# A change to a kernel

A Trainium2 kernel in raw Bass. Each change is traced through the code before it is run; then its result is given, and at the end why.

## The inputs

From the reference program:

~~~python
D_MODEL = 1024
BATCH = 1
SEQ = 512
DEPTH = 1
SSD_EXPAND = 2
D_INNER = SSD_EXPAND * D_MODEL
SSD_HEAD_DIM = 64
SSD_HEADS = D_INNER // SSD_HEAD_DIM
SSD_GROUPS = 8
SSD_STATE = 128
SSD_CONV = 5
SSD_CHUNK = 128
CONV_DIM = D_INNER + 2 * SSD_GROUPS * SSD_STATE
ATTN_HEAD_DIM = 64
ATTN_Q_HEADS = D_MODEL // ATTN_HEAD_DIM
ATTN_KV_HEADS = 4
ATTN_WIDTH = ATTN_Q_HEADS * ATTN_HEAD_DIM
KV_WIDTH = ATTN_KV_HEADS * ATTN_HEAD_DIM
WINDOW = 128
BLOCK = 128
N_BUCKETS = 32
MAX_DISTANCE = 128
D_FF = 4 * D_MODEL
EPS = 1e-6
IN_SPLITS = (D_INNER, CONV_DIM, 2 * SSD_HEADS, ATTN_WIDTH, KV_WIDTH, KV_WIDTH, 2 * D_MODEL)
N_IN = sum(IN_SPLITS)
N_MEM = 256
MIX_WIDTH = D_MODEL
M_HEADS = 4
M_WIDTH = MIX_WIDTH // 2
M_DV = M_WIDTH // M_HEADS
M_DK = M_DV // 2
CONV_K = 4
CHUNK = 64
F_BIAS_LO = 3.0
F_BIAS_HI = 6.0
A_HEADS = 4
A_DV = 128
A_WIDTH = A_HEADS * A_DV
Q_LORA = 256
KV_LORA = 128
NOPE_DIM = 128
ROPE_DIM = 64
A_QK = NOPE_DIM + ROPE_DIM
ROPE_THETA = 10000.0
X_HEADS = 4
def setup_inputs(seed=0):
    out = dict(first_inputs(seed))
    for name, value in second_inputs(seed + 1).items():
        if name != "x":
            out[name + "_2"] = value
    return out
def setup_inputs(seed=0):
    import zlib
    import numpy as np
    out = dict(_drawn_inputs(seed))
    spreads = {}
    factors = {'d_skip': 2.787,
     'attn_sink': 8.0,
     'norm_mix_g_2': 4.614,
     'conv_b_2': 7.895,
     'b_igate_2': 64.0,
     'm_out_g_2': 8.0,
     'cq_norm_g_2': 8.0,
     'ckv_norm_g_2': 6.325,
     'qk_norm_q_2': 8.0,
     'qk_norm_k_2': 8.0,
     'a_out_g_2': 7.409,
     'norm_x_g_2': 8.0,
     'norm_mem_g_2': 8.0,
     'xq_norm_g_2': 8.0,
     'xk_norm_g_2': 8.0,
     'norm_ffn_g_2': 4.51}
    for name, (base, spread) in spreads.items():
        noise = np.random.default_rng([zlib.crc32(name.encode()), seed]).standard_normal(out[name].shape)
        drawn = base * np.exp(spread * noise) if base else spread * noise
        out[name] = __import__('jax').numpy.asarray(drawn.astype(out[name].dtype))
    for name, factor in factors.items():
        out[name] = (out[name] * factor).astype(out[name].dtype)
    return out
~~~

## The kernel

This version passes the check below. Parts that the changes do not touch are left out, as marked.

~~~python
from contextlib import ExitStack
import numpy as np
import concourse.bass as bass
from concourse import mybir
F32 = mybir.dt.float32
F32R = mybir.dt.float32r
I32 = mybir.dt.int32
ALU = mybir.AluOpType
ACT = mybir.ActivationFunctionType
AX = mybir.AxisListType
P = 128
S = 512
T = S // P
# ... lines 14 to 17 left out
D_INNER, GROUPS, STATE, HEADS, HD = 2048, 8, 128, 32, 64
R = HEADS // GROUPS
# ... lines 20 to 30 left out
M_HEADS, M_DV, M_DK = 4, 128, 64
# ... lines 32 to 40 left out
def build_program(nc, io, out):
    ctx = ExitStack()
    with ctx:
# ... lines 44 to 52 left out
        one = sb("one", [P, 1])
        lstat = sb("latent_stats", [P, 64])
        ident = sb("ident", [P, P])
# ... lines 56 to 62 left out
        with nc.sbuf_tensor("h_free_hi", [P, DB, S], F32), nc.sbuf_tensor("h_free_lo", [P, DB, S], F32) as h_free_lo:
# ... lines 64 to 66 left out
        with nc.sbuf_tensor("a_free_hi", [P, 16, S], F32) as a_free_hi, nc.sbuf_tensor("a_free_lo", [P, 16, S], F32) as a_free_lo:
# ... lines 68 to 71 left out
        with nc.sbuf_tensor("arena_rounded", [P, ARENA], F32R) as arena_rounded:
            pass
        arena = sb("arena", [P, ARENA])
        banks = [ctx.enter_context(nc.psum_tensor(f"bank{i}", [P, 512], F32)) for i in range(8)]
# ... lines 76 to 79 left out
        with nc.sbuf_tensor("moving_free", [P, 2 * T - 1, S], F32) as moving_free:
            pass
        moving = sb("decay_moving", [P, 2 * T - 1, S], F32R)
# ... lines 83 to 86 left out
        def A(off, n):
            return arena[:, off:off + n]
# ... lines 89 to 258 left out
        L_gate_m = [Linear(1, DB, 256, [0, 128], column_panels(w_in2, 1024, 1))]
# ... lines 260 to 274 left out
        acc_free = sem("acc_free")
# ... lines 276 to 386 left out
        def pe_panel_tokens(pe, L, i, j0, X, only=None, width=None, between=None, between_k=0):
            xh, xl = X
            slot = (L.p0 + j0) % 2
            width = width or L.w
            for j in range(T // 2):
                if only is not None and j != only:
                    continue
                blk = L.b0 + i * L.nb + j
                pe.wait_ge(acc_free, blk - 3)
                for t in range(2):
                    tok = slice((2 * j + t) * P, (2 * j + t + 1) * P)
                    for k in range(L.kb):
                        if t and between and k == between_k:
                            between()
                        if j == t == 0:
                            wait_quarter(pe, L, i, k)
                        wh, wl = (w[:, slot, k * width:(k + 1) * width] for w in (w_hi, w_lo))
                        for n, (a, b) in enumerate(((xh, wh), (xl, wh), (xh, wl))):
                            mm = pe.matmul(banks[blk % 4][:, t * width:(t + 1) * width], a[:, k, tok], b,
                                           start=(k == 0 and n == 0), stop=(k == L.kb - 1 and n == 2))
                mm.then_inc(acc_ready, 1)
# ... lines 408 to 421 left out
        def preload(act, func):
            if preloads["n"]:
                act.wait_ge(warmed, preloads["n"])
            preloads["n"] += 1
            act.activation(warm[:], one[:], func).then_inc(warmed, 1)
        h_x = (h_hi, h_lo)
# ... lines 428 to 492 left out
        nx_sq, nx_acc, nx_sum, nx_root, nx_hi, nx_lo, nx_add = (sem(f"nx_{k}") for k in ("sq", "acc", "sum", "root", "hi", "lo", "add"))
# ... lines 494 to 573 left out
        def seam_piece_dve(dve, n, j):
            high, low = SEAM_MEM if j < 4 else SEAM_W
            dve.wait_ge(mem_hi, 8 * n + j + 1)
            dve.tensor_tensor(low[:, j % 4, :], SEAM_RING[n][j % 2][:], high[:, j % 4, :].bitcast(F32), ALU.subtract).then_inc(mem_lo, 1)
# ... lines 578 to 639 left out
        def unscaled_dve(dve, gain, b, dst=h_x, src=None):
# ... lines 641 to 643 left out
            dve.scalar_tensor_tensor(dst[1][:, b, :], src, colv(gain, b), dst[0][:, b, :].bitcast(F32), ALU.mult, ALU.subtract).then_inc(nx_lo, 1)
# ... lines 645 to 803 left out
        CHD = A(o, 256).rearrange("p (n d h) -> p n d h", n=T, d=2); o += 256
# ... lines 805 to 835 left out
        def dt_stage_act(act):
# ... lines 837 to 840 left out
            act.activation(tmps[7][:, 0:64], colv("a_log", 0, 64), ACT.Exp).then_inc(dt_act, 1)
            act.wait_ge(dt_dve, 1)
            act.activation(tmps[2], tmps[1], ACT.Exp).then_inc(dt_act, 1)
# ... lines 844 to 852 left out
            act.activation(OUTD, banks[5][:, 0:256], ACT.Exp).then_inc(dt_act, 1)
            act.activation(STW, banks[5][:, 256:512], ACT.Exp).then_inc(dt_act, 1)
# ... lines 855 to 908 left out
        def sums_set_pool(pool):
            plus, zero = (c.unsqueeze(2).broadcast_to([P, 2, S]) for c in (one[:], cmask[:, 0:1]))
            pool.tensor_tensor(a_lo[:, 12:14, :], zero, plus, ALU.subtract).then_inc(cs_set, 1)
# ... lines 912 to 928 left out
        def still_pool(pool, g, c):
# ... lines 930 to 933 left out
            for d in range(2):
                pool.tensor_tensor(STILL[g % 2][d], CS_S[d].bitcast(F32), PICK_G[:, g:g + 1].broadcast_to([P, S]), ALU.mult).then_inc(st_made, 1)
# ... lines 936 to 1036 left out
        def states_dve(dve, g):
            for n in range(3):
# ... lines 1039 to 1046 left out
                kept = CHD[:, n, :, g * R:(g + 1) * R].unsqueeze(3).broadcast_to([P, 2, R, HD])
# ... lines 1048 to 1089 left out
        def chunk_act(act, g, c):
# ... lines 1091 to 1094 left out
            act.activation(EX, banks[4][:], ACT.Exp).then_inc(df_exp, 1)
# ... lines 1096 to 1169 left out
        def gate_act(act, L, b, dst, c0):
            act.wait_ge(acc_ready, L.b0 + b + 1)
            act.activation(dst, acc(L, b), ACT.Sigmoid, bias=colv("b_gate", c0 + b)).then_inc(acc_free, 1)
# ... lines 1173 to 1176 left out
        def attn_sigmoid_act(act, b):
            act.activation(ATTN_GATE[b], ATTN_GATE[b], ACT.Sigmoid, bias=colv("b_gate", DB + b)).then_inc(gate_made, 1)
# ... lines 1179 to 1227 left out
        def split_low_dve(dve, panel):
            slot, half = panel % 2, slice(DB * P, DB * 2 * P)
            dve.wait_ge(high_by_act, HIGH_BY_ACT.index(panel) + 1)
            dve.tensor_tensor(w_lo[:, slot, half], raw[:, slot, half], w_hi[:, slot, half].bitcast(F32), ALU.subtract).then_inc(low_by_dve, 1)
# ... lines 1232 to 1397 left out
        def attn_act(act, units, mem, hooks=None):
            n0 = at_base["act"]
            at_base["act"] += len(units)
            def probs(u):
# ... lines 1402 to 1406 left out
                act.activation(L, L, ACT.Exp, scale=-1.0, bias=stat[:, s:s + 1], accum_out=stat[:, s + 1:s + 2]).then_inc(at_p, 1)
# ... lines 1408 to 1604 left out
        def window_v_dve(dve, g):
# ... lines 1606 to 1608 left out
            dve.tensor_tensor(VSTACK[g % 2][:, :, 64:128], acc(L, 1)[:, 0:256].rearrange("p (t f) -> p t f", t=T),
                              VSTACK[g % 2][:, :, 0:64].bitcast(F32), ALU.subtract).then_inc(acc_free, 1)
# ... lines 1611 to 1647 left out
        def window_attn_act(act, hooks):
            def probs(u):
# ... lines 1650 to 1653 left out
                act.activation(L, L, ACT.Exp, scale=-1.0, bias=stat[:, s:s + 1], accum_out=stat[:, s + 1:s + 2]).then_inc(at_p, 1)
# ... lines 1655 to 1689 left out
        def window_attn_dve(dve, hooks):
# ... lines 1691 to 1711 left out
            def low(u):
# ... lines 1713 to 1716 left out
                dve.tensor_tensor(PT_LO[v % 2][cut], turned[u % 2][:, 0:(k1 - k0) * P].rearrange("p (k q) -> p k q", q=P),
                                  PT_HI[v % 2][cut].bitcast(F32), ALU.subtract).then_inc(wa_lo, 1)
# ... lines 1719 to 1724 left out
            def out_low(v):
# ... lines 1726 to 1728 left out
                dve.tensor_tensor(a_lo[cut], PAIRS[v % 2], a_hi[cut].bitcast(F32), ALU.subtract).then_inc(wa_out, 1)
# ... lines 1730 to 1809 left out
        def mix_dve(dve):
            def low(b):
                dve.wait_ge(mix_hi, b + 1)
                dve.tensor_tensor(a_lo[:, b, :], YS[:, b, :], a_hi[:, b, :].bitcast(F32), ALU.subtract).then_inc(mix_lo, 1)
# ... lines 1814 to 1838 left out
        def mlp_pe(pe, k):
            for half in range(2):
                L1, L2 = L_mlp[k][half]
                if half:
                    pe_linear(pe, L1, h_x)
                else:
                    pe_panel_rows(pe, L1, 0, h_x, normed(("pre_mlp", "ffn")[k]), ready_high=normed_high(("pre_mlp", "ffn")[k]))
# ... lines 1846 to 1848 left out
                    with pe.Fori(0, L1.n // 2 - 1) as i:
                        for j in range(2):
                            pe_panel(pe, L1, i * 2 + (2 + j), j, h_x)
# ... lines 1852 to 1863 left out
        def mlp_act(act, k):
            for half in range(2):
# ... lines 1866 to 1882 left out
                if half == 1 and k == 0:
                    seam_load_act(act, 1)
                    preload(act, ACT.Sqrt)
# ... lines 1886 to 1892 left out
        def mlp_dve(dve, k):
            for half in range(2):
                L1, L2 = L_mlp[k][half]
                n0 = 32 * k + 16 * half
                def low(b):
                    dve.wait_ge(ml_hi, n0 + b + 1)
                    dve.tensor_tensor(a_lo[:, b, :], SQR[b % 2], a_hi[:, b, :].bitcast(F32), ALU.subtract).then_inc(ml_lo, 1)
# ... lines 1900 to 1925 left out
        def split_act(act, src, d, n=S):
            sp_n["act"] += 1
            act.activation(a_hi[:, d, 0:n], src, ACT.Copy).then_inc(sp_hi, 1)
        def split_dve(dve, src, d, n=S):
            sp_n["dve"] += 1
            dve.wait_ge(sp_hi, sp_n["dve"])
            dve.tensor_tensor(a_lo[:, d, 0:n], src, a_hi[:, d, 0:n].bitcast(F32), ALU.subtract).then_inc(sp_lo, 1)
        def flat(t, b0, n):
            return t[:, b0:b0 + n, :].rearrange("p b s -> p (b s)")
        QM = A(0, 1024).rearrange("p (b s) -> p b s", b=2)
        KM = A(1024, 1024).rearrange("p (b s) -> p b s", b=2)
        RING = [A(2048, 512), A(2560, 512)]
# ... lines 1938 to 1943 stand in the diff
        CONV_IN = [a_free_hi[:, b, :] for b in (13, 14, 5, 6)]
        HEAD_TOTAL, HEAD_SIZE = small[:, 48:52], small[:, 52:56]
        HEAD_INVERSE = [small[:, 56 + 4 * i:60 + 4 * i] for i in range(2)]
        GCOL = small[:, 72:88].rearrange("p (t h) -> p t h", t=T)
        NCOL = small[:, 88:104].rearrange("p (t h) -> p t h", t=T)
# ... lines 1949 to 1958 stand in the diff
        AK, BK = (w.rearrange("p (t f) -> p t f", t=T) for w in (A(4096, 256), a_free_hi[:, 4, 0:256]))
        CQT = A(7444, 1024).rearrange("p (t f) -> p t f", t=T)
        CKT = A(8468, T * LOW_W).rearrange("p (t f) -> p t f", t=T)
        GATES = CKT[:, :, IF_AT:LOW_W]
        KX = a_free_hi[:, 15, 0:256].rearrange("p (t f) -> p t f", t=T)
        KR2 = a_free_hi[:, 12, :].rearrange("p (t f) -> p t f", t=T)
        TURNED = [A(o, 256).rearrange("p (h f) -> p h f", h=A_HEADS) for o in (4096, 9492)]
        QT = [flat(t, 0, 3)[:, 768 * i:768 * (i + 1)] for t in (a_free_hi, a_free_lo) for i in range(2)]
        RT = [A(3072 + 256 * t, 256) for t in range(T)]
        KT = [RING[0], RING[1], a_free_lo[:, 3, :], a_free_hi[:, 15, :]]
        SQUARES = [a_free_hi[:, 3, :], a_free_hi[:, 12, :]]
        K_SQUARES = [a_free_hi[:, b, 256 * i:256 * (i + 1)].rearrange("p (h f) -> p h f", h=2) for b in (3, 12) for i in range(2)]
        VL = flat(a_free_lo, 11, 4).rearrange("p (h t f) -> p h t f", h=A_HEADS, t=T)
        QN, KN = a_free_hi[:, 4:8, :], a_free_lo[:, 4:8, :]
        QR, KR = a_free_hi[:, 13:15, :], [a_free_lo[:, 15, :], moving_free[:, 6, :]]
        OA = A(0, 2048).rearrange("p (t f) -> p t f", t=T)
        free6 = [t[:, b, :] for t in (a_free_hi, a_free_lo) for b in (8, 9, 10)]
        AMEM = free6[0:4], free6[4:6]
        MEMB = A(2048, 2048)
        ml = {k: sem("ms_" + k) for k in ("km", "rows", "rows_in", "conv", "uc", "qk", "act", "dve", "pe", "arg", "exp", "w", "num", "out", "sq", "inverse", "padded", "bc", "head", "ss", "root")}
        lt = {k: sem("lt_" + k) for k in ("ang", "sin", "table", "ss", "root", "inverse", "low", "kr", "red", "qn", "kn", "turn", "kept")}
        def rope_tables_dve(dve):
# ... lines 1981 to 1989 left out
            dve_link(dve.tensor_tensor(a.rearrange(t_f, t=T), pos.unsqueeze(2).broadcast_to([P, T, 32]),
                                       colv("inv", 0, 32).unsqueeze(1).broadcast_to([P, T, 32]), ALU.mult))
# ... lines 1992 to 2007 left out
        def rope_gains_pool(pool):
            pool.wait_ge(lt["sin"], 3)
            pool.wait_ge(gains_loaded, 32)
            for first, c_table, s_table in ((ROPE, AK, BK), (0, AQ, BQ)):
                g1, g2 = (m_ge[:, first + 32 * i:first + 32 * i + 32].unsqueeze(1).broadcast_to([P, T, 32]) for i in range(2))
# ... lines 2013 to 2025 left out
        def conv_dve2(dve):
# ... lines 2027 to 2029 left out
            for b in range(5):
                if b < 4:
# ... lines 2032 to 2035 left out
                    for k in range(CONV2 - 1):
# ... lines 2037 to 2041 left out
                        ins = dve.scalar_tensor_tensor(dst[:, sh:S], src[:, 0:S - sh], colv(f"conv2_w{k}", b), dst[:, sh:S], ALU.mult, ALU.add)
# ... lines 2043 to 2064 left out
        def gates_dve(dve):
# ... lines 2066 to 2078 left out
            dve.scalar_tensor_tensor(lf, f, 0.0, e, ALU.min, ALU.subtract).then_inc(ml["dve"], 1)
        def rows_sums_dve(dve):
            r2, r3, r4, r5 = ROW
            dve_link(dve.memset(DECAY_ROWS, 0.0))
            dve.wait_ge(ml["rows_in"], 1)
# ... lines 2084 to 2098 left out
        def gates_act(act):
# ... lines 2100 to 2103 left out
            act.activation(e, r2, ACT.Exp).then_inc(ml["act"], 1)
# ... lines 2105 to 2107 left out
        def tokens_act(act, L, i, dst, func=ACT.Copy, width=None, only=None):
            width = width or L.w
            for j in range(T // 2):
                if only is not None and j != only:
# ... lines 2112 to 2121 left out
        def cq_act(act, j):
            tokens_act(act, L_cq, 0, lambda t: CQT[:, t, :], only=j)
        def ckv_act(act, j):
            tokens_act(act, L_low, 0, lambda t: CKT[:, t, :], width=LOW_W, only=j)
        def low_rank_squares_act(act, parts):
            unused = flat(a_free_hi, 4, 4)
# ... lines 2128 to 2145 left out
        def low_rank_dve(dve):
# ... lines 2147 to 2149 left out
            dve_link(dve.tensor_tensor(KX, CKT[:, :, 128:192], lstat[:, 8:12].unsqueeze(2).broadcast_to([P, T, ROPE]), ALU.mult))
# ... lines 2151 to 2165 left out
        def q_sums_dve(dve, i):
# ... lines 2167 to 2169 left out
            sq = SQUARES[i % 2][:, 0:384].rearrange("p (h f) -> p h f", h=2)
            dve.tensor_reduce(lstat[:, c:c + 2], sq[:, :, 0:NOPE], AX.X, ALU.add)
            dve.tensor_reduce(lstat[:, c + 4:c + 6], sq[:, :, NOPE:A_QK], AX.X, ALU.add).then_inc(lt["red"], 1)
        def q_norm_dve(dve, t):
# ... lines 2174 to 2177 left out
            dve.tensor_tensor(q[:, :, 0:NOPE], q[:, :, 0:NOPE], lstat[:, c:c + 4].unsqueeze(2).broadcast_to([P, A_HEADS, NOPE]), ALU.mult)
            dve_link(dve.tensor_tensor(TURNED[0], q[:, :, NOPE:A_QK], lstat[:, c + 4:c + 8].unsqueeze(2).broadcast_to([P, A_HEADS, ROPE]), ALU.mult))
            tables = (w[:, t:t + 1, :].broadcast_to([P, A_HEADS, ROPE]) for w in (AQ, BQ))
# ... lines 2181 to 2196 left out
            act.activation(lstat[:, 44:60], lstat[:, 44:60], ACT.Sqrt, scale=1.0 / NOPE, bias=eps_col).then_inc(lt["root"], 1)
        def k_norm_dve(dve):
            dve.wait_ge(lt["root"], T + 2)
            dve_link(dve.reciprocal(lstat[:, 44:60], lstat[:, 44:60]))
            for t in range(T):
# ... lines 2202 to 2212 stand in the diff
            if f < 2:
                pe.wait_ge(lt["qn"], 2 * f + 2)
                parts = [(c * 256 + n * P, RT[2 * f + n][:, c * P:(c + 1) * P]) for c in range(2) for n in range(2)]
            elif f < 6:
                pe.wait_ge(lt["qn"], f - 1)
                parts = [(h * P, QT[f - 2][:, h * A_QK:h * A_QK + NOPE]) for h in range(A_HEADS)]
            else:
                pe.wait_ge(lt["kn"], f - 5)
                parts = [(h * P, KT[f - 6][:, h * P:(h + 1) * P]) for h in range(A_HEADS)]
            for c, part in parts:
                mm = pe.transpose(bank[:, c:c + P], part, ident[:])
            mm.then_inc(lt["turn"], 1)
        def turned_act(act, f):
            act.wait_ge(lt["turn"], f + 1)
            bank = turned_bank(f)
            if f < 2:
                first = 256 * f
                act.activation(QR[:, :, first:first + 256], bank[:].rearrange("p (c s) -> p c s", c=2), ACT.Copy).then_inc(lt["kept"], 1)
            else:
                dst, gain, t = (QN, "qn", f - 2) if f < 6 else (KN, "kn", f - 6)
                act.activation(dst[:, :, t * P:(t + 1) * P], bank[:].rearrange("p (h f) -> p h f", h=A_HEADS), ACT.Copy,
                               scale=colv(gain)).then_inc(lt["kept"], 1)
        def up_pe(pe, L, i, k0, width, first=0, c0=0):
# ... lines 2236 to 2239 left out
            for k in range(L.kb):
                c = c0 + (2 * k + j) * width
                wh, wl = (w[:, L.p0 % 2, c:c + width] for w in (w_hi, w_lo))
                for n, (a, b) in enumerate(((a_hi, wh), (a_lo, wh), (a_hi, wl))):
                    mm = pe.matmul(banks[blk % 4][:, 0:width], a[:, k0 + k, tok], b, start=(k == 0 and n == 0), stop=(k == L.kb - 1 and n == 2))
            mm.then_inc(acc_ready, 1)
        def query_key_pe(pe, L, c, h):
            blk, slot = head_block(h), L.p0 % 2
            pe.wait_ge(acc_free, blk - 3)
            for n, (a, b) in enumerate(((w_hi, a_hi), (w_hi, a_lo), (w_lo, a_hi))):
                mm = pe.matmul(banks[blk % 4][:], a[:, slot, c:c + P], b[:, h, :], start=(n == 0), stop=(n == 2))
            mm.then_inc(acc_ready, 1)
        def mlstm_pe(pe):
            pe_panel_rows(pe, L_u, 0, h_x, normed("mix2"), ready_high=normed_high("mix2"))
            pe.wait_ge(*seam_kept(1))
            pe_panel_with_root(pe, L_u, 1, 4)
            pe_panel_tokens(pe, L_cq, 0, 0, h_x)
            pe_panel_tokens(pe, L_va, 0, 0, h_x)
            pe_panel_tokens(pe, L_low, 0, 0, h_x, width=LOW_W)
# ... lines 2259 to 2265 left out
            pe_panel_tokens(pe, L_vb, 0, 0, h_x, only=0)
            pe_panel_tokens(pe, L_vb, 0, 0, h_x, only=1, between=query_features_pe, between_k=5)
# ... lines 2268 to 2272 left out
            for t in range(T):
                mm = pe.transpose(banks[7][:, t * P:(t + 1) * P], KR2[:, t, :], ident[:])
# ... lines 2275 to 2279 left out
            for bank, part in ((banks[5], GATE_PARTS[6]), (banks[6], GATES[:, :, 0:M_HEADS])):
                for t in range(T):
                    mm = pe.transpose(bank[0:M_HEADS, t * P:(t + 1) * P], part[:, t, :], ident[:])
            mm.then_inc(ml["rows"], 1)
            pe_panel_tokens(pe, L_gate_m[0], 0, 0, h_x)
# ... lines 2285 to 2287 left out
                up_pe(pe, L_ukv, i, 10, 512)
            pe.wait_ge(ml["rows_in"], 1)
            pe_panel_tokens(pe, L_gate_m[1], 0, 0, h_x, only=0)
            pe.wait_ge(ml["dve"], 4)
            for r, c in ((0, 0), (3, 16)):
# ... lines 2293 to 2313 stand in the diff
            pe.wait_ge(ml["padded"], h + 1)
            for bs in part:
                u = 4 * h + bs
                if u >= 2:
                    pe.wait_ge(ml["w"], u - 1)
                pe.matmul(QK_RING[u % 2][:, 0:S - bs * P], KM[:, h // 2, bs * P:(bs + 1) * P], Q_PADDED[:, h, bs * P:S],
# ... lines 2320 to 2339 stand in the diff
            dve.tensor_tensor(MDIAG[h % 2].rearrange(blocks, t=T), BC[h % 2][:].rearrange(blocks, t=T),
                              MMASK.unsqueeze(1).broadcast_to([P, T, P]), ALU.add).then_inc(ml["arg"], 1)
        def mlstm_exp_act(act, h):
            act.wait_ge(ml["arg"], h + 1)
            if h >= 3:
                act.wait_ge(ml["num"], 4 * (h - 2))
            for bs in range(T):
                n, g, E = S - bs * P, GCOL[:, bs, h:h + 1], EWS[h % 3][bs]
                ins = act.activation(E[:, 0:P], MDIAG[h % 2][:, bs * P:(bs + 1) * P], ACT.Exp, bias=g)
                if n > P:
                    ins = act.activation(E[:, P:n], BC[h % 2][:, (bs + 1) * P:S], ACT.Exp, bias=g)
                ins.then_inc(ml["exp"], 1)
        def mlstm_act(act):
# ... lines 2353 to 2360 left out
            for j in range(2):
                tokens_act(act, L_va, 0, lambda t: VM[:, t, 1:3, 0:128], only=j)
# ... lines 2363 to 2371 left out
            tokens_act(act, L_vb, 0, lambda t: VM[:, t, 3:5, 0:128], only=0)
            low_rank_scale_act(act)
            act_to_features(act, a_x, 8, 2, lambda b: colv("cq", b), T, banks[4:6])
            tokens_act(act, L_vb, 0, lambda t: VM[:, t, 3:5, 0:128], only=1)
# ... lines 2376 to 2379 left out
            split_high_act(act, L_gate_m[0])
# ... lines 2381 to 2387 left out
            act.activation(ROW[0], banks[6][0:4, :], ACT.Copy).then_inc(ml["rows_in"], 1)
            tokens_act(act, L_gate_m[0], 0, lambda t: OM[:, t, 0:256])
            split_high_act(act, L_gate_m[1])
# ... lines 2391 to 2393 left out
            act.wait_ge(acc_free, L_gate_m[0].b0 + 2)
            act.activation(OM[:, :, 0:256], OM[:, :, 0:256], ACT.Sigmoid)
            tokens_act(act, L_gate_m[1], 0, lambda t: OM[:, t, 256:512], ACT.Sigmoid, only=0)
            preload(act, ACT.Exp)
            turned_act(act, 0)
            turned_act(act, 1)
            act.wait_ge(ml["pe"], 1)
            act.activation(GCOL, banks[6][:, 0:16].rearrange("p (t h) -> p t h", t=T), ACT.Copy)
            act.activation(NCOL, banks[6][:, 16:32].rearrange("p (t h) -> p t h", t=T), ACT.Exp, scale=-1.0).then_inc(ml["act"], 1)
            act.wait_ge(ml["act"], 3)
            mlstm_exp_act(act, 0)
            turned_act(act, 2)
# ... lines 2406 to 2425 stand in the diff
            ones_v = VM[:, :, :, 128:129]
            dve.memset(ones_v, 1.0)
            conv_dve2(dve)
            gates_dve(dve)
            low_rank_dve(dve)
# ... lines 2431 to 2445 left out
            for h in range(M_HEADS):
                if h + 1 < M_HEADS:
                    mlstm_arg_dve(dve, h + 1)
                for bs in range(T):
                    u = 4 * h + bs
                    n = S - bs * P
                    E = EWS[h % 3][bs]
                    dve.wait_ge(ml["exp"], u + 1)
                    dve.wait_ge(ml["qk"], u + 1)
                    dve.scalar_tensor_tensor(E, QK_RING[u % 2][:, 0:n], M_DK ** -0.5, E, ALU.mult, ALU.mult).then_inc(ml["w"], 1)
                if h == M_HEADS - 1:
# ... lines 2457 to 2459 left out
        def mlstm_out_dve(dve, h):
            total, size, inverse = HEAD_TOTAL, HEAD_SIZE, HEAD_INVERSE[h % 2]
            dve.wait_ge(ml["num"], 4 * h + T)
            for bj in range(T):
                ins = dve.tensor_copy(total[:, bj:bj + 1], NUM[bj][:, 128:129])
# ... lines 2465 to 2467 left out
            if h >= 2:
                dve.wait_ge(ml["sq"], 4 * (h - 1))
            dve_link(dve.reciprocal(inverse, size))
            for bj in range(T):
                gated = OM[:, bj, h * P:(h + 1) * P]
                dve.scalar_tensor_tensor(gated, NUM[bj][:, 0:128], inverse[:, bj:bj + 1], gated, ALU.mult, ALU.mult).then_inc(ml["out"], 1)
        def heads_root_act(act):
# ... lines 2475 to 2477 left out
            preload(act, ACT.Exp)
# ... lines 2479 to 2481 left out
        def heads_scale_act(act, h):
# ... lines 2483 to 2485 left out
            for bj in range(T):
                ins = act.activation(OM[:, bj, sl], OM[:, bj, sl], ACT.Copy, scale=rstd[:, 4 * h + bj:4 * h + bj + 1])
            ins.then_inc(ml["head"], 1)
        def latent_units():
            units = []
            for h in range(A_HEADS):
                for n in range(T):
                    nk = (n + 1) * P
                    sl = slice(n * P, (n + 1) * P)
                    units.append(dict(q=[(QN[:, h, sl], KN[:, h, 0:nk]), (QR[:, h // 2, sl], KR[h % 2][:, 0:nk])], n=nk,
                                      bias=cmask[:, (3 - n) * P:S], scale=A_QK ** -0.5, low=3e38, sink=None, loaded=None,
                                      v=[VL[:, h, kb, :] for kb in range(n + 1)], out=OA[:, n, h * P:(h + 1) * P],
                                      square=(a_free_hi[:, 15, 0:P], ss[:, 4 * h + n:4 * h + n + 1])))
            return units
        HEAD_AT = {"last": 2, "scale": 8, "turn": 10, "hi": 11, "lo": 12}
        def latent_pe(pe):
            first = tp_n["pe"]
            hooks = {HEAD_AT["turn"] + h: [lambda h=h: pe_to_features(pe, OM, T, h + 1, OM_RING, counted(ml["head"], 0), first=h)] for h in range(4)}
            hooks[HEAD_AT["last"]] = [lambda: mlstm_num_pe(pe, M_HEADS - 1)]
            def heads_out_pe(b, ks):
                pe.wait_ge(tp_free, first + 4)
                pe_panel(pe, L_out2, b // 2, b // 2, a_x, only=b % 2, ks=ks)
            for n in range(4):
# ... lines 2509 to 2514 stand in the diff
            pe.wait_ge(rs_x, rsx_n["pe"] + 1)
            rsx_n["pe"] += 1
            pe_to_features(pe, OA, T, 4)
        def latent_act(act):
            gain = gain_of("m_out")
            def last_head():
                mlstm_squares_act(act, M_HEADS - 1)
# ... lines 2522 to 2529 left out
        def latent_dve(dve):
            gain = gain_of("m_out")
            hooks = {}
            hooks[HEAD_AT["last"]] = [lambda: mlstm_out_dve(dve, M_HEADS - 1)]
# ... lines 2534 to 2545 left out
        def heads_norm_dve(dve, o_, inv_width):
            rs_n["dve"] += 1
            c = rs_n["dve"]
            dve.drain()
            dve.tensor_scalar(var[:, 0:16], ss[:, 0:16], inv_width, EPS, ALU.mult, ALU.add).then_inc(rs_var, 1)
            dve.wait_ge(rs_sqrt, c)
            dve_link(dve.reciprocal(rstd[:, 0:16], rstd[:, 0:16]))
            for h in range(4):
                for t in range(T):
# ... lines 2555 to 2560 stand in the diff
            pool.wait_ge(lt["red"], 4 * T)
            for h in range(M_HEADS):
                rows = (m_lt[:, 64:65], m_gt[:, 63:64])[h % 2].bitcast(F32)
                pool.tensor_tensor(Q_PADDED[:, h, :], QM[:, h // 2, :], rows.broadcast_to([P, S]), ALU.mult).then_inc(ml["padded"], 1)
            for n, rows in ((1, m_gt[:, 63:64]), (0, m_lt[:, 64:65])):
                if n == 0:
                    pool.wait_ge(ml["padded"], M_HEADS + 1)
                pool.tensor_tensor(KR[n], KR[0], rows.bitcast(F32).broadcast_to([P, S]), ALU.mult).then_inc(ml["padded"], 1)
        def memory_pool(pool):
            memory = MEMB.rearrange("p (b s) -> p b s", b=DB)
            pool.wait_ge(mem_loaded, 16 * 3)
            pool.wait_ge(acc_ready, L_gate_m[1].b0 + 2)
            parts = [slice(2 * i, 2 * i + 2) for i in range(4)]
            for k in parts:
                pool.tensor_tensor(h_hi[:, k, 0:N_MEM], memory[:, k], one[:].unsqueeze(2).broadcast_to([P, 2, N_MEM]), ALU.mult).then_inc(mem_hi, 1)
            for i, k in enumerate(parts):
                pool.wait_ge(mem_hi, 16 + i + 1)
                ins = pool.tensor_tensor(h_lo[:, k, 0:N_MEM], memory[:, k], h_hi[:, k, 0:N_MEM].bitcast(F32), ALU.subtract)
# ... lines 2579 to 2585 left out
        K_SQ = [a_free_hi[:, i, :] for i in range(2)]
        Q_SQ = [a_free_hi[:, 2 + i, :] for i in range(4)]
        XMEM = unit_memory(8192, N_MEM)
        X_TILES = N_MEM // P
        xk_red, xk_root, xk_scaled, xk_turned, xk_kept = (sem("xk_" + n) for n in ("red", "root", "scaled", "turned", "kept"))
        xq_red, xq_root, xq_scaled, xq_turned, xq_kept = (sem("xq_" + n) for n in ("red", "root", "scaled", "turned", "kept"))
# ... lines 2592 to 2596 left out
        def cross_pe(pe):
            for b in range(4):
                pe_panel(pe, L_out2, b // 2, b // 2, a_x, only=b % 2, ks=range(4, DB), ready=counted(tp_free, tp_n["pe"] - 4 - 4))
# ... lines 2600 to 2605 left out
            pe_panel_tokens(pe, L_qx, 0, 0, a_upper_x, only=0, between=lambda: root_row_pe(pe))
            pe_panel_tokens(pe, L_qx, 0, 0, a_upper_x, only=1)
            pe.wait_ge(xk_scaled, 2)
            for i in range(2):
                for h in range(2):
                    for t in range(X_TILES):
                        mm = pe.transpose(banks[6 + i][:, (2 * h + t) * P:(2 * h + t + 1) * P], XKT[i][:, t, h * P:(h + 1) * P], ident[:])
                mm.then_inc(xk_turned, 1)
            pe_panel_tokens(pe, L_qx, 1, 1, a_upper_x, only=0)
            pe_panel_tokens(pe, L_qx, 1, 1, a_upper_x, only=1, between=lambda: cross_turn_pe(pe, 0))
# ... lines 2616 to 2632 left out
        def out_part_pe(pe, j, ks, turned):
            pe.wait_ge(tp_free, turned + ks[-1] + 1)
            pe_panel(pe, L_ox, 0, 0, a_x, only=j, ks=ks)
        def memory_part_pe(pe, L, i, t, ks):
# ... lines 2637 to 2640 left out
            for k in ks:
# ... lines 2642 to 2644 left out
                for n, (a, b) in enumerate(((h_hi, wh), (h_lo, wh), (h_hi, wl))):
# ... lines 2646 to 2688 left out
        def cross_act(act):
# ... lines 2690 to 2716 left out
            preload(act, ACT.Exp)
# ... lines 2718 to 2722 left out
        def queries_scaled_dve(dve, i, tiles):
            rows = slice(tiles[0], tiles[-1] + 1)
            q = XQT[:, rows, i * 256:(i + 1) * 256].rearrange("p t (h f) -> p t h f", h=2)
            r = lstat[:, 8 + 8 * i:16 + 8 * i].rearrange("p (t h) -> p t h", h=2)[:, rows].unsqueeze(3).broadcast_to([P, len(tiles), 2, X_HD])
# ... lines 2727 to 2729 left out
        def cross_dve(dve):
# ... lines 2731 to 2737 left out
            for i in range(2):
                k = XKT[i].rearrange(t_h_f, h=2)
                r = lstat[:, 4 * i:4 * i + 4].rearrange("p (t h) -> p t h", h=2).unsqueeze(3).broadcast_to([P, X_TILES, 2, X_HD])
# ... lines 2741 to 2760 left out
        masks = ((ident[:], ALU.not_equal, 1, -1), (m_le[:], ALU.is_ge, -1, 1), (m_ge[:], ALU.is_ge, 1, -1),
# ... lines 2762 to 2765 left out
        def _(sp):
            cols_sync(sp, first_cols, first_cols_loaded)
            for L in Linear.made:
# ... lines 2769 to 2773 left out
                def load(i, j0):
# ... lines 2775 to 2785 left out
                    else:
                        for half, src in enumerate(L.src(i)):
# ... lines 2788 to 2798 left out
        def _(pool):
            for t, value in ((ident[:], 0.0), (m_le[:], 1.0), (m_ge[:], 1.0), (GT, 1.0), (LT, 1.0), (one[:], 1.0), (cmask[:], 0.0)):
# ... lines 2801 to 2809 left out
                               pattern=[[-1, P]], channel_multiplier=1).then_inc(const_made, 1)
            pool.wait_ge(const_made, N_CONST - 2)
            for m, src in ((m_gt, GT), (m_lt, LT)):
                pool.tensor_tensor(m[:], src, one[:].broadcast_to([P, P]), ALU.mult).then_inc(const_made, 1)
            pool.wait_ge(const_made, N_CONST)
            def beside(panel):
# ... lines 2816 to 2821 stand in the diff
                    rope_gains_pool(pool)
            def early_half(idx, slot, n):
                done = PIECES * (idx - sum(p < idx for p in HIGH_BY_ACT)) + 2 * EARLY_HALF.index(idx)
                for k in range(2):
                    part = slice(k * n, (k + 1) * n)
                    pool.tensor_tensor(w_hi[:, slot, part], raw[:, slot, part], one[:].broadcast_to([P, n]), ALU.mult).then_inc(split_hi, 1)
                for k in range(2):
                    part = slice(k * n, (k + 1) * n)
                    pool.wait_ge(split_hi, done + k + 1)
                    pool.tensor_tensor(w_lo[:, slot, part], raw[:, slot, part], w_hi[:, slot, part].bitcast(F32), ALU.subtract).then_inc(split_ready, 1)
            def split(idx, slot, size, landed, free):
# ... lines 2833 to 2845 left out
                if isinstance(idx, int) and idx < BY_PIECES:
                    for k in range(PIECES):
                        part = slice(k * n, (k + 1) * n)
                        pool.tensor_tensor(w_hi[:, slot, part], raw[:, slot, part], one[:].broadcast_to([P, n]), ALU.mult).then_inc(split_hi, 1)
                        pool.wait_ge(split_hi, idx * PIECES + k + 1)
                        ins = pool.tensor_tensor(w_lo[:, slot, part], raw[:, slot, part], w_hi[:, slot, part].bitcast(F32), ALU.subtract)
# ... lines 2852 to 2856 left out
                for k in range(0 if by_act else PIECES):
                    part = slice(k * n, (k + 1) * n)
                    pool.tensor_tensor(w_hi[:, slot, part], raw[:, slot, part], one[:].broadcast_to([P, n]), ALU.mult).then_inc(split_hi, 1)
                shared = isinstance(idx, int) and idx in LOW_SHARED
                for k in range(2 if early else 0, PIECES // 2 if shared else PIECES):
# ... lines 2862 to 2866 left out
                    ins = pool.tensor_tensor(w_lo[:, slot, part], raw[:, slot, part], w_hi[:, slot, part].bitcast(F32), ALU.subtract)
# ... lines 2868 to 2887 left out
        def _(act):
# ... lines 2889 to 2897 left out
            act_to_features(act, h_x, 0, DB, gain_of("pre_mix"), T, START_RING)
# ... lines 2899 to 2976 left out
~~~

## The check

Each version is built for the chip and then run in the instruction-level simulator with its race detector on. The run must end, and the outputs must be finite and agree with the reference within bounds. A version can fail by a data race, a semaphore race, a deadlock, NaN or inf, wrong values, a read of memory that it has not written, or a refusal by the build. The simulator fills memory that was never written with NaN and refuses most reads of bytes that still belong to an earlier tile.

## Change 1, to the kernel above

~~~diff
--- before.py
+++ after.py
@@ -1938,6 +1938,8 @@
         EW = A(3072, 1280)
         ROW = [r[0:4, :] for r in (a_free_lo[:, 8, :], A(4352, 512), a_free_lo[:, 9, :], a_free_hi[:, 8, :])]
         DECAY_ROWS = A(4352, 512)
+        DECAY_HI, DECAY_LO = moving[:, 0, :], moving[:, 1, :]
+        PICK_ROW = moving[:, 2, :].rearrange("p (h f) -> p h f", h=M_HEADS)
         GATE_PARTS = [A(9268 + 16 * i, 16).rearrange("p (t h) -> p t h", t=T) for i in range(7)]
         VM = A(4864, T * 5 * 129).rearrange("p (t h f) -> p t h f", t=T, h=5)
         OM = A(7444, 2048).rearrange("p (t f) -> p t f", t=T)
@@ -1949,10 +1951,11 @@
         EOFF = (0, 512, 896, 1152)
         EWS = [[EW[:, o:o + S - P * b] for b, o in enumerate(EOFF)],
                [flat(a_free_hi, 8, 3)[:, o:o + S - P * b] for b, o in enumerate(EOFF)],
-               [a_free_hi[:, 11, :], a_free_hi[:, 12, 0:384], a_free_hi[:, 15, 0:256], a_free_hi[:, 12, 384:512]]]
+               [a_free_hi[:, 11, :], a_free_hi[:, 12, 0:384], A(9748, 256), a_free_hi[:, 12, 384:512]]]
         MDIAG, MMASK = [a_free_lo[:, 8, :], a_free_lo[:, 9, :]], a_free_lo[:, 10, 0:P]
         OM_RING = banks[0:4]
-        QK_RING, NUM, BC = banks[4:6], banks[0:4], (banks[7], banks[6])
+        QK_RING, BC = banks[4:6], (banks[7], banks[6])
+        NUM = [banks[(L_gate_m[1].b0 + j // 2) % 4][:, j % 2 * 256:j % 2 * 256 + 129] for j in range(T)]
         Q_PADDED = a_free_hi[:, 0:M_HEADS, :]
         SINP, SINM, COS = (A(9748 + 128 * i, 128).rearrange("p (t f) -> p t f", t=T) for i in range(3))
         AQ, BQ = (a_free_hi[:, 11, 256 * i:256 * (i + 1)].rearrange("p (t f) -> p t f", t=T) for i in range(2))
@@ -2202,11 +2205,12 @@
                 k = KT[t].rearrange("p (h f) -> p h f", h=A_HEADS)
                 r = lstat[:, 44 + 4 * t:48 + 4 * t].unsqueeze(2).broadcast_to([P, A_HEADS, NOPE])
                 dve.tensor_tensor(k, k, r, ALU.mult).then_inc(lt["kn"], 1)
+        TURNS_AT = {(0, 0): (4, 5), (0, 1): (6,), (1, 0): (7,), (1, 1): (8,), (2, 0): (9,)}
         def turned_bank(f):
-            return banks[4 + f] if f < 2 else banks[(L_gate_m[1].b0 + f) % 4]
+            return banks[4 + f] if f < 2 else banks[(L_gate_m[1].b0 + 2 + f % 2) % 4]
         def turn_pe(pe, f):
-            if f >= 6:
-                pe.wait_ge(lt["kept"], f - 3)
+            if f >= 4:
+                pe.wait_ge(lt["kept"], f - 1)
             elif f >= 2:
                 pe.wait_ge(acc_free, L_gate_m[1].b0 + f - 3)
             bank = turned_bank(f)
@@ -2293,21 +2297,21 @@
                 for t in range(T):
                     mm = pe.transpose(banks[6][:, c + t * 4:c + t * 4 + 4], ROW[r][:, t * P:(t + 1) * P], ident[0:4, 0:4])
             mm.then_inc(ml["pe"], 1)
+            pe.wait_ge(ml["rows_in"], 4)
             mlstm_bc_pe(pe, 0)
             for f in range(4):
                 turn_pe(pe, f)
-            def second_decay_pe():
-                pe.wait_ge(ml["act"], 3)
-                mlstm_bc_pe(pe, 1)
-            pe_panel_tokens(pe, L_gate_m[1], 0, 0, h_x, only=1, between=second_decay_pe, between_k=2)
-            for f in range(4, 10):
-                turn_pe(pe, f)
+            pe.wait_ge(ml["act"], 3)
+            mlstm_bc_pe(pe, 1)
+            pe_panel_tokens(pe, L_gate_m[1], 0, 0, h_x, only=1)
             pe.wait_ge(lt["kept"], 2)
             for h in range(M_HEADS):
-                for part in (range(0, 2), range(2, T)):
+                for i, part in enumerate((range(0, 2), range(2, T))):
                     mlstm_qk_pe(pe, h, part)
                     if h:
                         mlstm_num_pe(pe, h - 1, part)
+                    for f in TURNS_AT.get((h, i), ()):
+                        turn_pe(pe, f)
                 if h + 2 < M_HEADS:
                     mlstm_bc_pe(pe, h + 2)
         def mlstm_qk_pe(pe, h, part):
@@ -2320,20 +2324,21 @@
                           start=True, stop=True).then_inc(ml["qk"], 1)
         def mlstm_num_pe(pe, h, part=range(T)):
             if h == 0 and part[0] == 0:
-                pe.wait_ge(lt["kept"], 10)
+                pe.wait_ge(acc_free, L_gate_m[1].b0 + 2)
             for bj in part:
                 u = 4 * h + bj
                 pe.wait_ge(ml["w"], u + 1)
                 if h:
-                    pe.wait_ge(ml["sq"], u - 3)
+                    pe.wait_ge(ml["sq"], 4 * (h - 1) + bj // 2 * 2 + 2)
                 for bs in range(bj + 1):
                     c = (bj - bs) * P
-                    mm = pe.matmul(NUM[bj][:, 0:129], EWS[h % 3][bs][:, c:c + P], VM[:, bs, h + 1, :], start=(bs == 0), stop=(bs == bj))
+                    mm = pe.matmul(NUM[bj], EWS[h % 3][bs][:, c:c + P], VM[:, bs, h + 1, :], start=(bs == 0), stop=(bs == bj))
                 mm.then_inc(ml["num"], 1)
         def mlstm_bc_pe(pe, h):
             if h >= 2:
                 pe.wait_ge(ml["exp"], 4 * (h - 1))
-            pe.matmul(BC[h % 2][:], ident[:, h:h + 1].broadcast_to([P, P]), DECAY_ROWS, start=True, stop=True).then_inc(ml["bc"], 1)
+            pe.matmul(BC[h % 2][:], PICK_ROW[:, h, :], DECAY_HI, start=True, stop=False)
+            pe.matmul(BC[h % 2][:], PICK_ROW[:, h, :], DECAY_LO, start=False, stop=True).then_inc(ml["bc"], 1)
         def mlstm_arg_dve(dve, h):
             dve.wait_ge(ml["bc"], h + 1)
             blocks = "p (t f) -> p t f"
@@ -2406,20 +2411,23 @@
             turned_act(act, 3)
             mlstm_exp_act(act, 1)
             tokens_act(act, L_gate_m[1], 0, lambda t: OM[:, t, 256:512], only=1)
-            for f in range(4, 10):
+            for f in range(4, 7):
                 turned_act(act, f)
-            for h in range(M_HEADS - 1):
-                if h + 2 < M_HEADS:
-                    mlstm_exp_act(act, h + 2)
-                if h == 0:
-                    act.wait_ge(acc_free, L_gate_m[1].b0 + 2)
-                    act.activation(OM[:, 2:4, 256:512], OM[:, 2:4, 256:512], ACT.Sigmoid).then_inc(ml["act"], 1)
-                    preload(act, ACT.Exp)
-                mlstm_squares_act(act, h)
+            mlstm_exp_act(act, 2)
+            turned_act(act, 7)
+            mlstm_squares_act(act, 0)
+            turned_act(act, 8)
+            mlstm_exp_act(act, 3)
+            turned_act(act, 9)
+            mlstm_squares_act(act, 1)
+            act.wait_ge(acc_free, L_gate_m[1].b0 + 2)
+            act.activation(OM[:, 2:4, 256:512], OM[:, 2:4, 256:512], ACT.Sigmoid).then_inc(ml["act"], 1)
+            preload(act, ACT.Exp)
+            mlstm_squares_act(act, 2)
         def mlstm_squares_act(act, h):
             for bj in range(T):
                 u = 4 * h + bj
-                act.wait_ge(ml["out"], u + 1)
+                act.wait_ge(ml["out"], 4 * h + bj // 2 * 2 + 2)
                 act.activation(a_free_lo[:, h, bj * P:(bj + 1) * P], NUM[bj][:, 0:128], ACT.Square, scale=HEAD_INVERSE[h % 2][:, bj:bj + 1],
                                accum_out=lstat[:, u:u + 1]).then_inc(ml["sq"], 1)
         def mlstm_dve(dve):
@@ -2509,6 +2517,7 @@
                 hooks[16 + n] = [lambda n=n: heads_out_pe(n // 2, range(2 * (n % 2), 2 * (n % 2) + 2))]
             pe.wait_ge(ml["w"], T * M_HEADS)
             pe.wait_ge(ml["padded"], M_HEADS + 2)
+            pe.wait_ge(lt["kept"], 10)
             attn_pe(pe, latent_units(), AMEM, hooks)
             for b in range(2, 4):
                 heads_out_pe(b, range(0, 4))
@@ -2555,6 +2564,14 @@
                     hs = o_[:, t, h * P:(h + 1) * P]
                     ins = dve.tensor_scalar(hs, hs, rstd[:, 4 * h + t:4 * h + t + 1], None, ALU.mult)
             ins.then_inc(rs_x, 1)
+        def decay_rows_pool(pool):
+            pool.wait_ge(ml["dve"], 3)
+            pool.tensor_tensor(PICK_ROW, ident[:, 0:M_HEADS].unsqueeze(2).broadcast_to([P, M_HEADS, P]),
+                               one[:].unsqueeze(2).broadcast_to([P, M_HEADS, P]), ALU.mult).then_inc(ml["rows_in"], 1)
+            pool.wait_ge(ml["dve"], 4)
+            pool.tensor_tensor(DECAY_HI, DECAY_ROWS, one[:].broadcast_to([P, S]), ALU.mult).then_inc(ml["rows_in"], 1)
+            pool.wait_ge(ml["rows_in"], 3)
+            pool.tensor_tensor(DECAY_LO, DECAY_ROWS, DECAY_HI.bitcast(F32), ALU.subtract).then_inc(ml["rows_in"], 1)
         def heads_query_pool(pool):
             pool.wait_ge(acc_free, L_uq.b0 + 1)
             pool.wait_ge(lt["turn"], 4)
@@ -2816,6 +2833,7 @@
                 for make, *at in sums_before.get(panel, ()):
                     make(pool, *at)
                 if panel == L_out2.p0:
+                    decay_rows_pool(pool)
                     heads_query_pool(pool)
                     memory_pool(pool)
                 if panel == L_vb.p0:
~~~

### Trace

1. The hunks, in order.
 - Layout: `DECAY_HI`, `DECAY_LO`, `PICK_ROW` take `moving` rows 0 to 2 (F32R). `EWS[2][2]` moves from `a_free_hi[:, 15, 0:256]` to `A(9748, 256)`. `NUM` becomes four 129-column slices, two per bank, in banks b0%4 and (b0+1)%4, with b0 = `L_gate_m[1].b0`.
 - Turns: `TURNS_AT` is new. Turn banks for f>=2 become b0+2 and b0+3 (mod 4); the wait for f>=4 is `kept` f-1.
 - `mlstm_pe`: waits `rows_in` 4, runs `bc(1)` before the gate panel's second half, and interleaves turns 4 to 9.
 - `mlstm_num_pe`, `mlstm_bc_pe`: new waits; a two-part F32R broadcast product.
 - ACT: new order of turned copies, exps, squares and sigmoid; `out` wait by pairs.
 - `latent_pe`: wait `kept` 10. Pool: `decay_rows_pool`, called ahead of `heads_query_pool`.

2. Do two `NUM` groups in one bank break accumulation? The `bj` loop completes all `bs` for one `bj` before the next `start`. The Trainium skill's PSUM page says `first_mm` clears bits over the bank, not data. `NUM[0]`, columns 0:129, has finished accumulating when `NUM[1]`, columns 256:385, starts, so its sum survives. Both slices fit in 512 columns.

3. Can PE write a bank while ACT or DVE reads it? DVE reads only after `num` 4h+4. ACT waits `out` 4h+2 for bj 0,1 and 4h+4 for bj 2,3, so both DVE reads of that bank are done. PE for head h waits `sq` 4(h-1)+2 or 4(h-1)+4, so both squares of that bank are done. For head 1 these are 2,2,4,4; for head 3 they are 10,10,12,12. For head 0, `acc_free` b0+2 says both gate blocks have been read out. No same-bank overlap remains.

4. Turn banks. f=2 waits `acc_free` b0-1, which frees block b0-2, the last holder of bank (b0+2)%4. f=3 waits b0, freeing block b0-1. f=4 waits `kept` 3, hence copy f=2; f=9 waits `kept` 8, hence copy 7. Gate blocks use the two other banks, as does `NUM`. Closed.

5. Are the turn sources intact when read later? `QT[2]`, `QT[3]` lie in `a_free_lo` rows 0 to 2. Squares of head 0 write row 0, but ACT first does `turned_act` 4 to 7. `KT[2]` is `a_free_lo` row 3, written by head 3's squares in the latent stage. `KT[3]` is `a_free_hi` row 15, which explains the `EWS` move: its old 256 columns would have been overwritten by exp(2) before turn 9. `Q_PADDED` covers `QT[0]`, `QT[1]`; Pool waits `lt["turn"]` 4, after f=2 and 3. `KT[0]`, `KT[1]` lie in `MEMB`; its load is in left-out lines, but `MEMB` (2048:4096) also overlaps `EW` (3072:4352), live until head 3's num.

6. Is 9748:10004 free at exp(2)? It holds `SINP` and `SINM`, inputs of the gain tables. `AQ`/`BQ` occupy `a_free_hi` row 11, itself `EWS[2][0]`. The queries use those tables in `q_norm_dve`; turns 2 to 5 wait on `qn`, and exp(2) follows `turned_act` 6. `TURNED[1]` ends at 9748. No printed later reader of the sines is found.

7. Broadcast product. `PICK_ROW[k,h,m]` = ident[k,h], so the product gives `DECAY_ROWS[h,n]` on every partition. Hi and lo add under `start=True` then `start=False`, and both operands are F32R. Rows 4 to 127 are zero from the `memset`. The split is the mult-by-one and subtract idiom used for weights. Pool touches only SBUF. `one[:].unsqueeze(2)` broadcasts [P,1,1] to [P,4,128], legal as in `sums_set_pool`. The hi-lo remainder loses only a few last bits, so values stay close.

8. `rows_in` counting. ACT gives 1; Pool gives 2, 3 and 4. Could Pool's first increment satisfy the waits for 1? It follows `ml["dve"]` 3. `rows_sums_dve` waits `rows_in` 1 right after its memset; if increment 3 belongs to it, ACT's increment is ordered first. The increments inside 2066 to 2078 and 2084 to 2098 are left out. The printed final one of `gates_dve` may be the second: one for the argument of the exp, one for `lf`. This stays the least certain point. `DECAY_HI` waits `dve` 4, the same count PE uses for finished rows; `DECAY_LO` waits 3, so HI has landed; PE waits 4.

9. Does Pool reach `decay_rows_pool`? It sits at panel `L_out2.p0`. PE has used everything up to gate_m[1]'s first half by its own wait for `rows_in` 4. The slot of `L_out2.p0` is that of panel p0-2, while gate_m[1] would be p0-1 in the other slot. `heads_query_pool` waits turn 4, which needs `bc(0)`; the new call precedes it, so that cycle is avoided. The placement of `beside` against the split is left out.

10. Deadlock walk. PE: qk 0,1; turns 4,5 (kept 3,4 from ACT's turned 2,3); qk 2,3 (w 1,2); turn 6; `bc(2)` (exp 4). ACT: exp 0, turned 2,3, exp 1, tokens, turned 4,5,6, then exp(2) needing arg 3. DVE gives arg 3 at its h=1 start after w 4, with `bc` 3 available. PE h=1: qk 4,5 (w 3,4), num(0) first half, turn 7 (kept 6), qk 6,7 (w 5,6), num(0) second half, turn 8 (kept 7), `bc(3)` (exp 8).
 ACT then does turned 7 and squares(0). Since qk 6 waits w 5 before num 3, DVE cannot place out(0) before h=1's w; it must come later. It needs num 4, reached above. Then turned 8; exp(3) needs arg 4 and num 4, both reachable. PE h=2: qk 8,9 (w 7,8), num(1) (sq 2), turn 9 (kept 8). ACT turned 9, squares(1): out 8 needs num 8 and w up to 12, with exp(2) done. No cycle.

11. The late sigmoid on `OM[:, 2:4, 256:512]` now follows squares(1). Heads 0 and 1 use columns 0:256, so only out(2) needs it. That is in the `h == M_HEADS - 1` region, whose w 13 to 16 need only exp(3), already issued. out(1) never needs the sigmoid. The wait on `ml["act"]` 4 is presumably in 2457 to 2459, unchanged.

12. Overwrites around `bc`. `bc(0)` goes to bank 7 and `bc(1)` to bank 6 after `ml["act"]` 3, when GCOL and NCOL have been read. `MDIAG[0]` overwrites `ROW[0]` only after `bc` 1, behind the row transposes on PE. `moving` rows 0 to 2 do not meet `KR[1]` in row 6; earlier readers belong to the first half. Latent attention's reads of QN and KN are covered by `kept` 10.

13. Weighing. No fault is established. The riskiest new accesses are the shared `NUM` banks, closed by `4 * (h - 1) + bj // 2 * 2 + 2` and the paired `out` wait. The residual doubt is the meaning of `ml["dve"]` 3 for `rows_in`, along with unseen uses of `moving`. The forecast is that the version passes.

Verdict before the run: it passes the check (chance of passing: 80 in 100).

### Result

The version passed the check. It also gave the right result on a Trainium2 chip.

## Why change 1 passed

A near version failed with a data race:

~~~text
PsumBankConflict: PSUM bank conflict (core 0): Activation READ(bank3) and the earlier DVE READ(bank3) both use PSUM bank 3, partitions 0-31, and nothing orders them: the earlier instruction is DVE instruction #1413 and engine Activation is only synchronized with DVE instructions through #1412.
[cut]
~~~

From that version to this one:

~~~diff
--- before.py
+++ after.py
@@ -2330,5 +2330,5 @@
                 pe.wait_ge(ml["w"], u + 1)
                 if h:
-                    pe.wait_ge(ml["sq"], u - 3)
+                    pe.wait_ge(ml["sq"], 4 * (h - 1) + bj // 2 * 2 + 2)
                 for bs in range(bj + 1):
                     c = (bj - bs) * P
@@ -2428,5 +2428,5 @@
             for bj in range(T):
                 u = 4 * h + bj
-                act.wait_ge(ml["out"], u + 1)
+                act.wait_ge(ml["out"], 4 * h + bj // 2 * 2 + 2)
                 act.activation(a_free_lo[:, h, bj * P:(bj + 1) * P], NUM[bj][:, 0:128], ACT.Square, scale=HEAD_INVERSE[h % 2][:, bj:bj + 1],
                                accum_out=lstat[:, u:u + 1]).then_inc(ml["sq"], 1)
~~~

`NUM` now puts two 129-column slices in one bank: `NUM[0]` with `NUM[1]`, and `NUM[2]` with `NUM[3]`. The Trainium skill's PSUM page says two engines on the same bank and quadrant collide even at disjoint columns, two reads included. A wait per slice is therefore too weak.

In the near version ACT waited `ml["out"]` for `u + 1`. At bj 0 that is 4h+1, so ACT could read `NUM[0]` while DVE still read `NUM[1]`, whose increment is 4h+2. The message reports such a pair: ACT and DVE READ of bank 3, with ACT synchronized only through DVE #1412 and the conflict at #1413. It does not print the slices; the likely pair is an even-bj square against the next odd-bj DVE read. The passing wait, `4 * h + bj // 2 * 2 + 2`, gives 4h+2, 4h+2, 4h+4, 4h+4, so both DVE reads of the bank are complete.

The PE side has the same form. `u - 3` at bj 0 waited for one square, while PE could write a bank that ACT still read for the other. The new wait asks for both squares. That PE conflict is not shown by any run.

Sums survive sharing because each bj finishes its bs loop before the next `start`, and the skill says that flag clears bits, not data.

The trace in hindsight. The forecast was right, and step 3 decided it: it names both paired waits, and its counts 2,2,4,4 and 10,10,12,12 hold. Step 2 closes the accumulation risk.

Step 11 is false twice. "so only out(2) needs it": head 3 gates with columns 384:512, so out(3) needs the sigmoid too. "need only exp(3)": w 13 to 16 also wait `ml["qk"]` 13 to 16, and the PE reaches qk 15 and 16 only after num(2)'s first half, which waits `sq` 6.

Steps 8, 9, 10 and 11 rested partly on left-out lines: the owner of `ml["dve"]` 3, where Pool calls `beside`, where `mlstm_out_dve` is called, and the `act` wait. The pass settles these for the simulator. The chip's right result is a separate observation.

To carry over. When accumulators that had a PSUM bank each are packed two to a bank, check that every cross-engine wait covers the last access to either slice of that bank, reads against reads included, and not only the slice about to be used.
